# A change to a kernel

A Trainium2 kernel in raw Bass. Each change is traced through the code before it is run; then its result is given, and at the end why.

## The inputs

From the reference program:

~~~python
D_MODEL = 1024
BATCH = 1
SEQ = 2048
DEPTH = 1
CTX_LEN = 256
GRID_W = 64
W_LRU = D_MODEL // 2
W_POOL = D_MODEL // 4
W_CONF = D_MODEL // 4
W_MIX = W_LRU + W_POOL + W_CONF
LRU_HEADS = 8
LRU_HD = W_LRU // LRU_HEADS
LRU_CONV = 4
LRU_C = 8.0
POOL_WINDOWS = (2, 4, 8, 16)
POOL_GROUPS = len(POOL_WINDOWS)
POOL_GD = W_POOL // POOL_GROUPS
CONF_K = 31
IN_WIDTHS = (W_LRU, W_LRU, W_POOL, W_POOL, W_CONF, W_CONF, W_CONF)
N_IN = sum(IN_WIDTHS)
IN_SPLITS = tuple(int(v) for v in np.cumsum(IN_WIDTHS)[:-1])
EPS = 1e-6
LN_EPS = 1e-5
kernel_name = "hybrid_lru_pool_conformer_dit"
~~~

The reference program's inputs, by name, type and shape:

~~~text
x: float32 [1, 2048, 1024]
c: float32 [1, 1024]
ctx: float32 [1, 256, 1024]
c_ctx: float32 [1024]
w_mod: float32 [1, 1024, 3072]
b_mod: float32 [1, 3072]
g_pre: float32 [1, 1024]
w_in: float32 [1, 1024, 2304]
lru_conv_w: float32 [1, 4, 512]
lru_conv_b: float32 [1, 512]
lru_wa: float32 [1, 2, 8, 64, 64]
lru_ba: float32 [1, 2, 512]
lru_wx: float32 [1, 2, 8, 64, 64]
lru_bx: float32 [1, 2, 512]
lru_lambda: float32 [1, 2, 512]
pool_w: float32 [1, 4, 64, 64]
pool_scale: float32 [1, 256]
conf_dw: float32 [1, 31, 256]
conf_dw_b: float32 [1, 256]
conf_ln_g: float32 [1, 256]
conf_ln_b: float32 [1, 256]
conf_pw: float32 [1, 256, 256]
w_out: float32 [1, 1024, 1024]
g_post: float32 [1, 1024]
~~~

## The kernel

This version passes the check below. Parts that the changes do not touch are left out, as marked.

~~~python
import concourse.bass as bass
from concourse import mybir
from contextlib import ExitStack
P = 128
D = 1024
SEQ = 2048
CTX = 256
KD = D // P
CH = 512
NCH = SEQ // CH
TPC = CH // P
NT_IN = 18
V_LRU, G_LRU, V_POOL, G_POOL, V_CONF, GG_CONF, G_CONF = 0, 4, 8, 10, 12, 14, 16
N_LRU = 4
# ... lines 15 to 22 left out
PH = 8
EPS = 1e-6
LN_EPS = 1e-5
PAR = {}
# ... lines 27 to 33 stand in the diff
ORDER = [0, 1, 12, 14, 2, 13, 15, 3, 8, 9, 4, 5, 6, 7, 10, 11, 16, 17]
PROJECTIONS = [(o, c) for c in range(NCH) for o in (0, 1)] + [(o, c) for o in range(2, NT_IN - 2) for c in range(NCH)]
PROJECTIONS += [(16, 0), (16, 1), (17, 0), (17, 1), (16, 2), (17, 2), (16, 3), (17, 3)]
N_CU = N_LRU
# ... lines 38 to 52 left out
def unit_of(tile, chunk):
    return N_CU + UNITS.index((ORDER.index(tile), chunk))
# ... lines 55 to 60 left out
WIDE = range(N_CU + 2 * NCH, N_CU + GATES_AFTER[-1] + 1)
PU_BANK = [(0, 1, 6, 7)[U % 4] if U in WIDE else U % 2 for U in range(N_CU + len(UNITS))]
# ... lines 63 to 72 left out
def mixer_kernel(nc, x, ctx, par, w_mod, b_gate, g_post, w_in, gate_w, pool_w, conv_dw, conf_pw, w_out,
# ... lines 74 to 79 left out
    with es:
# ... lines 81 to 87 left out
            def take(self, name, shape, dt=f32):
                t = at(name, shape, self.off, dt)
                n = 4
                for v in shape[1:]:
                    n *= v
                self.off += (n + 31) // 32 * 32
                assert self.off <= self.limit, (name, self.off, self.limit)
                return t
        fixed = Area(base, end)
        x0 = fixed.off
        xTh = fixed.take("xTh", [P, KD, SEQ], f32r)
        xTl = fixed.take("xTl", [P, KD, SEQ], f32r)
        w0 = fixed.off
        wh = fixed.take("wh", [P, 2, KD, P], f32r)
        wl = fixed.take("wl", [P, 2, KD, P], f32r)
# ... lines 103 to 105 left out
        gacc = fixed.take("gacc", [P, D])
        onesk = fixed.take("onesk", [P, P])
        r0 = fixed.off
        wm = at("wm", [P, 8, KD, 256], x0)
        xg = at("xg", [P, KD, SEQ], x0 + 4 * KD * SEQ)
        wraw = at("wraw", [P, 2, KD, P], w0 + 4 * 2 * KD * P)
        c3 = (NCH - 1) * CH
        a2 = Area(r0, end)
        cbuf = a2.take("cbuf", [P, CTX // P, KD, P])
# ... lines 115 to 125 stand in the diff
        vbuf = a3.take("vbuf", [P, 2, 3 + CH])
        sph = a3.take("sph", [P, 2, CH], f32r)
# ... lines 128 to 134 left out
        MID_BYTES = a3.off - r0 - 4 * (CTX + SEQ)
# ... lines 136 to 143 left out
        xc0, mid0 = r0, r0 + 4 * (CTX + SEQ)
# ... lines 145 to 160 left out
        py = a4.take("py", [P, CH])
# ... lines 162 to 176 left out
        def z_cols(c):
            return slice(HALF + c % 2 * CH, HALF + c % 2 * CH + CH)
        a6 = Area(r0, end)
        xres = a6.take("xres", [P, 2, D])
        tout = a6.take("tout", [P, 2, D])
        sqj = a6.take("sqj", [P, D])
        gbc = a6.take("gbc", [P, D])
        gpo = a6.take("gpo", [P, D])
# ... lines 185 to 188 left out
        cs = col(0, 16)
# ... lines 190 to 192 left out
        sq2 = col(74, 8)
# ... lines 194 to 198 left out
        def par_col(name, i=0, n=1):
            return prm[:, PAR[name] + i:PAR[name] + i + n]
        bank = [es.enter_context(nc.psum_tensor(f"bank{i}", [P, CH], f32)) for i in range(8)]
        pu = [bank[b] for b in PU_BANK]
        gr = bank[2:4]
        gi_ = bank[4:6]
        tp = bank[4:8]
        junk = bank[2:4]
        lmu, lvar, lpo, pmb = bank[2], bank[3], bank[4:6], bank[6:8]
        ob = [bank[2:4], bank[4:6], bank[0:2], bank[6:8]]
        gob = bank[6:8]
        def sem(name):
# ... lines 211 to 220 stand in the diff
        s_tp, s_f, s_hh, s_hl = sem("transposed"), sem("modulated"), sem("hT_hi"), sem("hT_lo")
        s_wr, s_whi, s_wlo = [sem(f"w_raw_in{b}") for b in range(2)], sem("w_hi"), sem("w_lo")
        s_pu, s_ev = sem("unit_done"), sem("unit_evacuated")
        s_us = [sem(f"u_stored{b}") for b in range(U_SLOTS)]
        s_gz, s_gw, s_gwh, s_gwl = sem("gatew_zeroed"), sem("gatew_in"), sem("gatew_hi"), sem("gatew_lo")
        s_v, s_cv = [sem(f"v_in{b}") for b in range(2)], sem("convolved")
        s_sh, s_sl, s_pg, s_sig = sem("split_hi"), sem("split_lo"), sem("gates_done"), sem("sigmoids")
# ... lines 228 to 254 left out
        GROUPS = [("ctx", CTX // P)] + [(c, TPC) for c in range(NCH)]
        def tiles_before(g):
            return 0 if g == 0 else CTX // P + TPC * (g - 1)
        def group_cols(g):
            return (c3, c3 + CTX) if g == 0 else ((g - 1) * CH, g * CH)
        def rows(g, i, k0, k1):
            if g == 0:
                return cbuf[:, i, k0:k1, :]
            a = (g - 1) * CH + i * P
            return xg[:, k0:k1, a:a + P]
# ... lines 265 to 270 left out
        def slices(ap):
            return ap.rearrange("p (k j) -> p k j", j=P)
# ... lines 273 to 277 left out
        W_JOBS = [(t, early_w(t)) for t in range(4)] + [(ORDER[o], (wh[:, o % 2], wl[:, o % 2])) for o in range(2, NT_IN)]
        def w_raw(w):
            return ewraw[:, w - 2] if w in (2, 3) else wraw[:, w % 2]
# ... lines 281 to 296 left out
        rest = [("unit", n) for n in range(GATES_AFTER[-1] + 1, len(UNITS))]
# ... lines 298 to 315 left out
        TILES = [(c, i) for c in range(NCH) for i in range(TPC)]
# ... lines 317 to 325 left out
        def _(sp):
            sp.dma_start(prm[:], par).then_inc(s_par, 16)
            def load_rows(g):
                src = ctx if g == 0 else x[(g - 1) * CH:g * CH, :]
# ... lines 330 to 340 stand in the diff
                sp.dma_start(w_raw(w), w_in[W_JOBS[w][0]]).then_inc(s_wr[w % 2], 16)
            def store_out(n):
                sp.wait_ge(s_of, n + 1)
                if n + 1 < len(TILES):
                    sp.dma_start(out[n * P:(n + 1) * P, :], tout[:, n % 2, :]).then_inc(s_out[n % 2], 16)
                    return
                for h in range(2):
                    hs = slice(h * CH, (h + 1) * CH)
                    sp.wait_ge(s_of, n + 1 + h)
                    sp.dma_start(out[n * P:(n + 1) * P, hs], tout[:, n % 2, hs]).then_inc(s_out[n % 2], 16)
            for m in range(8):
                sp.dma_start(wm[:, m], w_mod[m]).then_inc(s_wm[m], 16)
                if m == 0:
# ... lines 354 to 372 stand in the diff
                if U < N_CU:
                    dst, src = uc_dram[U], ustage[:, U % U_SLOTS, 0:CTX]
# ... lines 375 to 382 left out
            def load_conv_w(j):
                if j >= 2:
                    sp.wait_ge(s_pu, N_CU + CONV_AT[j - 2] + 1)
                sp.dma_start(cwraw[:, j % 2], conv_dw[j]).then_inc(s_cwr[j % 2], 16)
            def load_conv_z(j):
                if j < Z_SLOTS:
                    sp.wait_ge(s_czero, 2)
                else:
                    sp.wait_ge(s_pu, N_CU + CONV_AT[j - Z_SLOTS] + 1)
                half, rows_ = divmod(j, P // GROUP_CH)
                for tile, dst in ((V_CONF + half, cz), (GG_CONF + half, cg)):
                    for c in range(NCH):
                        U = unit_of(tile, c)
# ... lines 396 to 398 left out
            def behind_unit(n):
                for o in range(2, NT_IN):
                    if n == LAST_OF[o - 2]:
                        load_w(o + 2)
# ... lines 403 to 405 left out
            def behind_store(n):
# ... lines 407 to 411 left out
                for j in range(N_CONV):
                    if n == (CONV_AT[j - Z_SLOTS] if j >= Z_SLOTS else CONV_AT[0] - 6 + j):
# ... lines 414 to 422 stand in the diff
            def load_item(n):
                c, k = ITEMS[n]
# ... lines 425 to 433 left out
                U = unit_of(gt, c)
# ... lines 435 to 437 left out
            def load_wo(k):
                if k == 0:
                    sp.wait_ge(s_pu, N_CU + HALF_DONE + 1)
                sp.dma_start(wo_raw(k), w_out[k * P:(k + 1) * P, :]).then_inc(s_wor[k], 16)
            for kind, n in TAIL:
                if kind == "item" and n + 3 < KD:
                    load_item(n + 3)
                if kind == "unit":
                    behind_unit(n)
                    store_u(N_CU + n)
# ... lines 448 to 468 left out
            sp.dma_start(posc2[:], pos_col).then_inc(s_p2c, 16)
            for kind, n in STAGE5:
                if kind == "item":
                    load_item(n)
                else:
# ... lines 474 to 476 left out
                    sp.dma_start(posr2[:, n % 2, :], pos_row[n // TPC, :, n % TPC, :]).then_inc(s_xr[n % 2], 16)
# ... lines 478 to 483 left out
        def _(pool):
# ... lines 485 to 487 left out
            g.memset(onesk[:], 1.0 / 256.0).then_inc(s_ones, 1)
            g.memset(ident[:], 0.0).then_inc(s_id, 1)
# ... lines 490 to 501 stand in the diff
                    idx = 8 * gi + k
                    pool.wait_ge(s_f, idx + 1)
# ... lines 504 to 521 stand in the diff
            g.memset(czl[:].bitcast(f32), 0.0).then_inc(s_czero, 1)
# ... lines 523 to 527 left out
            def load_v(p):
# ... lines 529 to 532 left out
                if c == "ctx":
                    pool.wait_ge(s_us[t % U_SLOTS], 16 * (t // U_SLOTS + 1))
                    g.dma_start(vbuf[:, p % 2, 2:2 + CTX], uc_dram[t]).then_inc(s_v[p % 2], 16)
                else:
                    a, b = max(c * CH - 2, 0), min((c + 1) * CH + 1, SEQ)
                    U = unit_of(V_LRU + t, NCH - 1)
# ... lines 539 to 542 left out
            def gate_w_hi(t):
# ... lines 544 to 548 left out
                for i, h in enumerate((slice(0, 64), slice(64, 128))):
# ... lines 550 to 572 left out
            def add_y(q):
# ... lines 574 to 576 left out
                for d, c in enumerate(step_chunks(s)):
                    pool.wait_ge(s_st, 2 * q + d + 1)
                    yc = yrow[:, c * CH:(c + 1) * CH]
                    g.tensor_tensor(out=yc, in0=yc, in1=Qb[:, d, :], op=ALU.add).then_inc(s_ya, 1)
# ... lines 581 to 588 left out
            def load_pool(n):
# ... lines 590 to 592 left out
                U = unit_of(V_POOL + i, NCH - 1)
# ... lines 594 to 648 left out
            def pool_sums(n):
                pool.wait_ge(s_pool, zero_waits(n))
                pool.wait_ge(s_pvi, 16 * (n + 1))
                if n == 0:
                    pool.wait_ge(s_pu, N_CU + CONV_AT[-1] + 1)
                h = slice(64, 128)
                g.tensor_tensor(out=pa[:, 0:W2 - 1], in0=pv[:, 0:W2 - 1], in1=pv[:, 1:W2], op=ALU.add).then_inc(s_pa, 1)
                pool.wait_ge(s_pa, n // 2 + 1)
                g.tensor_tensor(out=pb[h, 0:W2 - 3], in0=pa[h, 0:W2 - 3], in1=pa[h, 2:W2 - 1], op=ALU.add).then_inc(s_psm, 1)
# ... lines 658 to 669 left out
            def z_hi(n):
                c, k = ITEMS[n]
                pool.wait_ge(s_z, n + 1)
                if k == 0 and c < 2:
                    pool.wait_ge(s_pu, N_CU + (THREE_DONE if c == 0 else len(UNITS) - 1) + 1)
                if c >= 2 and k == 0:
                    pool.wait_ge(s_om, TPC * (c - 1))
                round_hi(xTh[:, k, z_cols(c)], yb[:, n % 3, :]).then_inc(s_zh, 1)
# ... lines 678 to 704 left out
            for kind, n in STAGE5:
                if kind == "item":
                    z_hi(n)
                else:
# ... lines 709 to 711 left out
                    g.tensor_tensor(out=xres[:, n % 2, 0:CH], in0=xres[:, n % 2, 0:CH], in1=posr2[:, n % 2, :],
                                    op=ALU.add).then_inc(s_xp, 1)
                    g.tensor_tensor(out=xres[:, n % 2, CH:D], in0=xres[:, n % 2, CH:D], in1=posc2[:],
                                    op=ALU.add).then_inc(s_xp, 1)
        @block.scalar
        def _(act):
            a = nc.scalar
            act.wait_ge(s_par, 16)
            a.activation(cs, par_col("c", 0, 16), ACT.Silu).then_inc(s_cs, 1)
            a.activation(lt[:, 0:8], par_col("lam", 0, 8), ACT.Abs).then_inc(s_el, 1)
            act.wait_ge(s_el, 1)
            a.activation(lt[:, 8:16], lt[:, 0:8], ACT.Exp, scale=-1.0).then_inc(s_el, 1)
            def w_hi(w):
                act.wait_ge(s_wr[w % 2], 16 * (w // 2 + 1))
                if w_slot_free(w):
                    act.wait_ge(s_pu, w_slot_free(w))
# ... lines 728 to 750 stand in the diff
                a.activation(rst[:, 0:n], ssq[:, 0:n], ACT.Sqrt, bias=epsc, scale=1.0 / D).then_inc(s_sd, 1)
            def modulate(gi, ks=range(KD)):
                n = GROUPS[gi][1] * P
                so = mo + (16 if gi == 0 else 0)
                for k in ks:
                    idx = 8 * gi + k
                    act.wait_ge(s_tp, idx + 1)
                    if idx >= 4:
                        act.wait_ge(s_hh, idx - 3)
                        act.wait_ge(s_hl, idx - 3)
                    a.activation(fbuf[:, idx % 4, 0:n], tp[idx % 4][:, 0:n], ACT.Identity,
                                 scale=col(so + k), bias=col(so + 8 + k)).then_inc(s_f, 1)
            def evac(U):
                act.wait_ge(s_pu, U + 1)
                if U >= U_SLOTS:
                    act.wait_ge(s_us[U % U_SLOTS], 16 * (U // U_SLOTS))
                o, c = UNITS[U - N_CU] if U >= N_CU else (None, None)
                if U < N_CU:
                    ins = a.activation(ustage[:, U % U_SLOTS, 0:CTX], pu[U][:, 0:CTX], ACT.Copy)
                elif o == "conv":
                    ins = a.activation(ustage[:, U % U_SLOTS, 0:NPH], pu[U][:, 0:NPH], ACT.Identity,
                                       bias=par_col("conf_dw_b", c))
                elif ORDER[o] in CONV_TILES:
                    ins = a.activation(phases(ustage[:, U % U_SLOTS, :], CH // PHASES), by_phase(pu[U][:]), ACT.Copy)
                else:
                    ins = a.activation(ustage[:, U % U_SLOTS, :], pu[U][:], ACT.Copy)
                ins.then_inc(s_ev, 1)
            def sigmoids(q):
                t, s = divmod(q, NCH + 1)
                n = CTX if s == 0 else CH
                act.wait_ge(s_pg, q + 1)
                for d in range(2):
                    r = gr[d][:, 0:n]
                    a.activation(r, r, ACT.Sigmoid, bias=par_col("lru_ba", 4 * d + t)).then_inc(s_sig, 1)
                for d in range(2):
                    if q:
                        act.wait_ge(s_st, 2 * (q - 1) + d + 1)
                    a.activation(Ib[:, d, 0:n], gi_[d][:, 0:n], ACT.Sigmoid,
                                 bias=par_col("lru_bx", 4 * d + t)).then_inc(s_sig, 1)
            def decays(q):
                t, s = divmod(q, NCH + 1)
                n = CTX if s == 0 else CH
# ... lines 793 to 801 left out
            def roots(q):
                s = q % (NCH + 1)
                n = CTX if s == 0 else CH
                for d in range(2):
                    act.wait_ge(s_m2, 2 * q + d + 1)
                    root = Qb[:, d, 0:n]
                    a.activation(root, root, ACT.Sqrt).then_inc(s_rt, 1)
# ... lines 809 to 812 left out
            def conv_w_hi(j):
                act.wait_ge(s_cwr[j % 2], 16 * (j // 2 + 1))
                if j >= 2:
                    act.wait_ge(s_pu, N_CU + CONV_AT[j - 2] + 1)
# ... lines 817 to 851 stand in the diff
                        w_hi(w)
# ... lines 853 to 855 left out
                evac(N_CU + n)
# ... lines 857 to 870 left out
            def pool_evac(m):
# ... lines 872 to 875 left out
                a.activation(pyo[:], pmb[m % 2][:], ACT.Copy, scale=par_col("pool_scale", i)).then_inc(s_pye, 1)
            def ln_squares(m):
                for i in range(2):
# ... lines 879 to 881 left out
                    a.activation(lq[:, i, :], lr[:, m % 2, i, :], ACT.Square).then_inc(s_lsq, 1)
# ... lines 883 to 887 left out
            def ln_swish(m):
                for i in range(2):
                    act.wait_ge(s_lzn, 2 * m + i + 1)
                    z = lr[:, m % 2, i, :]
                    a.activation(z, z, ACT.Silu, scale=par_col("ln_g", i),
                                 bias=par_col("ln_b", i)).then_inc(s_lsi, 1)
# ... lines 894 to 900 left out
            def out_weights_hi(k):
                act.wait_ge(s_wor[k], 16)
                if k == 0:
                    act.wait_ge(s_pu, N_CU + HALF_DONE + 1)
# ... lines 905 to 925 left out
            for kind, m in STAGE5:
                if kind == "item":
                    gate_silu(m)
                else:
# ... lines 930 to 932 left out
                    for h in range(2):
                        act.wait_ge(s_om, products(m, h))
                        a.activation(sqj[:, h * CH:(h + 1) * CH], ob[m % 4][h][:], ACT.Square,
                                     accum_out=ss2[:, h:h + 1]).then_inc(s_osq, 1)
                    act.wait_ge(s_oss, m + 1)
                    a.activation(rs2, ssum, ACT.Sqrt, bias=epsc, scale=1.0 / D).then_inc(s_ort, 1)
        @block.vector
        def _(dve):
            v = nc.vector
            chain = [0]
            def link(ins):
                chain[0] += 1
                ins.then_inc(s_dve, 1)
# ... lines 946 to 951 stand in the diff
            e, y, y2, sr = lt[:, 8:16], lt[:, 0:8], lt[:, 16:24], lt[:, 24:32]
            link(v.tensor_scalar(y2, e, 2.0, None, ALU.add))
# ... lines 954 to 956 left out
            link(v.tensor_scalar(sr, y2, 1.0 / 21.0, 1.0 / 19.0, ALU.mult, ALU.add))
            for j in range(17, 0, -2):
                link(v.tensor_tensor(out=sr, in0=sr, in1=y2, op=ALU.mult))
                link(v.tensor_scalar(sr, sr, 1.0 / j, None, ALU.add))
            link(v.tensor_tensor(out=sr, in0=sr, in1=y, op=ALU.mult))
            link(v.tensor_scalar(y, par_col("lam", 0, 8), -1.0, 0.0, ALU.mult, ALU.max))
            link(stt(sr, sr, 2.0, y, ALU.mult, ALU.add))
# ... lines 964 to 966 left out
            def w_lo(w):
# ... lines 968 to 982 stand in the diff
                for i in range(n):
                    r = rows(gi, i, 0, KD)
                    ins = v.tensor_scalar(r, r, rst[:, 4 + i:5 + i], None, ALU.mult)
                ins.then_inc(s_xh, 1)
            def lo_group(gi, ks=range(KD)):
                a, b = group_cols(gi)
                for k in ks:
                    idx = 8 * gi + k
                    dve.wait_ge(s_hh, idx + 1)
                    v.tensor_tensor(out=low_place(gi, k), in0=fbuf[:, idx % 4, 0:b - a],
                                    in1=xTh[:, k, a:b].bitcast(f32), op=ALU.subtract).then_inc(s_hl, 1)
# ... lines 994 to 1000 stand in the diff
                for s, off in ((0, mo), (1, mo + 16)):
                    link(stt(col(off, 8), m[:, s, 8:16], 1.0, par_col("b_mod", 8, 8), ALU.add, ALU.add))
                    link(v.tensor_tensor(out=col(off, 8), in0=col(off, 8), in1=par_col("g_pre", 0, 8), op=ALU.mult))
                    link(v.tensor_tensor(out=col(off + 8, 8), in0=m[:, s, 0:8], in1=par_col("b_mod", 0, 8), op=ALU.add))
                v.memset(carry, 0.0).then_inc(s_sc, 1)
            first, second = range(0, KD // 2), range(KD // 2, KD)
# ... lines 1007 to 1032 stand in the diff
                    v.tensor_tensor(out=gwl[h, :, h], in0=gwr[h], in1=gwh[h, :, h].bitcast(f32),
                                    op=ALU.subtract).then_inc(s_gwl, 1)
            def conv(p):
                t, j = divmod(p, NCH + 1)
                c = PIECES[j]
                n = CTX if c == "ctx" else CH
# ... lines 1039 to 1047 left out
                w = [par_col("conv_w", 4 * t + i) for i in range(4)]
                link(v.tensor_scalar(dst, vb[:, 0:n], w[0], par_col("conv_b", t), ALU.mult, ALU.add))
                link(stt(dst, vb[:, 1:1 + n], w[1], dst, ALU.mult, ALU.add))
                link(stt(dst, vb[:, 2:2 + n], w[2], dst, ALU.mult, ALU.add))
                stt(dst, vb[:, 3:3 + n], w[3], dst, ALU.mult, ALU.add).then_inc(s_cv, 1)
                dve.wait_ge(s_cv, p + 1)
            def one_minus_a2(q):
                n = CTX if q % (NCH + 1) == 0 else CH
                for d in range(2):
                    dve.wait_ge(s_exp, 2 * q + d + 1)
                    stt(Qb[:, d, 0:n], Qb[:, d, 0:n], 1.0, gr[d][:, 0:n], ALU.add, ALU.mult).then_inc(s_m2, 1)
            def scans(q):
                t, s = divmod(q, NCH + 1)
                n = CTX if s == 0 else CH
# ... lines 1062 to 1094 left out
            def gate_sum(m):
# ... lines 1096 to 1101 left out
                stt(acc, wgp[:, k, :], cs[:, 2 * k:2 * k + 1], acc, ALU.mult, ALU.add).then_inc(s_ga, 1)
# ... lines 1103 to 1143 left out
            def pool_diff(n):
# ... lines 1145 to 1147 left out
                else:
                    W2, up, add = CH + 2 * PH, slice(64, 128), ALU.add
# ... lines 1150 to 1217 left out
            for h in range(2):
                hs = slice(h * CH, (h + 1) * CH)
                link(stt(gbc[:, hs], gob[h][:], 256.0, gbc[:, hs], ALU.mult, ALU.add))
# ... lines 1221 to 1226 left out
            for kind, n in STAGE5:
                if kind == "item":
                    z_item(n)
                else:
                    if n >= 2:
                        dve.wait_ge(s_out[n % 2], 16 * (n // 2))
                    for h in range(2):
                        hs = slice(h * CH, (h + 1) * CH)
                        dve.wait_ge(s_osq, 2 * n + h + 1)
                        if h:
                            v.tensor_tensor(out=ssum, in0=ss2[:, 0:1], in1=ss2[:, 1:2], op=ALU.add).then_inc(s_oss, 1)
# ... lines 1238 to 1244 left out
                    for cols in ((slice(0, CH), slice(CH, D)) if last else (slice(0, D),)):
                        stt(tout[:, n % 2, cols], tout[:, n % 2, cols], rr2, xres[:, n % 2, cols],
                            ALU.mult, ALU.add).then_inc(s_of, 1)
        @block.tensor
        def _(pe):
            mm = nc.tensor.matmul
            def mm3(out, wh_, wl_, xh_, xl_, first, last):
# ... lines 1252 to 1271 stand in the diff
                    pe.wait_ge(s_id, 2)
                for k in ks:
                    idx = 8 * gi + k
                    if idx >= 4:
                        pe.wait_ge(s_f, idx - 3)
                    for i in range(GROUPS[gi][1]):
# ... lines 1278 to 1290 stand in the diff
                    pe.wait_ge(s_cwlo, c + 1)
                    pe.wait_ge(s_czl, c + 1)
                    pe.wait_ge(s_ev, evacuations_before(U))
                    for m in range(SHIFTS):
                        ins = mm3(pu[U][:, 0:NPH], cwh[:, c % 2, m, :], cwl[:, c % 2, m, :], czh[:, c % Z_SLOTS, m:m + NPH],
                                  czl[:, c % Z_SLOTS, m:m + NPH], m == 0, m == SHIFTS - 1)
                    ins.then_inc(s_pu, 1)
# ... lines 1298 to 1306 stand in the diff
                if s == 0:
                    pe.wait_ge(s_gwl, 2 * t + 2)
# ... lines 1309 to 1314 left out
                    b = gi_[m // 2] if m % 2 else gr[m // 2]
                    ins = mm3(b[:, 0:n], gwh[:, m, :], gwl[:, m, :], sph[:, d, 0:n], spl[:, d, 0:n], True, True)
# ... lines 1317 to 1338 stand in the diff
                if q < STEPS and GATES_AFTER[q] == n:
                    gates(q)
                    q += 1
            assert q == STEPS
            def gate_row():
                pe.wait_ge(s_ga, KD)
                pe.wait_ge(s_pye, 2 * NCH)
                for h in range(2):
                    mm(gob[h][:], onesk[:], gacc[:, h * CH:(h + 1) * CH], start=True, stop=True).then_inc(s_gmm, 1)
            for kind, n in TAIL:
                if kind == "unit":
                    unit(n)
                    if n == THREE_DONE:
                        gate_row()
                if kind == "mu":
# ... lines 1354 to 1359 left out
                    for i in range(2):
                        ins = mm(lmu[:], onesk[:], la[:, i, :], start=(i == 0), stop=(i == 1))
                    ins.then_inc(s_mu, 1)
                if kind == "var":
# ... lines 1364 to 1366 left out
                    for i in range(2):
                        ins = mm(lvar[:], onesk[:], lq[:, i, :], start=(i == 0), stop=(i == 1))
# ... lines 1369 to 1395 left out
            pe.wait_ge(s_ev, N_CU + len(UNITS))
# ... lines 1397 to 1428 left out
        return np.concatenate([np.sin(ang), np.cos(ang)], axis=-1).astype(np.float32)
    row = enc(np.arange(SEQ) // 64).reshape(NCH, TPC, P, D // 2).transpose(0, 2, 1, 3)
    return np.ascontiguousarray(row), enc(np.arange(P) % 64)
def pool_edges():
    import numpy as np
    e = np.ones((P, 2, 2, PH), np.float32)
    for i, h, w in ((0, 0, 2), (0, 1, 4), (1, 0, 8), (1, 1, 16)):
        for t in range(PH):
            e[64 * h:64 * h + 64, i, 0, t] = w / min(w, t + w // 2)
            back = PH - t
            e[64 * h:64 * h + 64, i, 1, t] = w / min(w, back + w // 2)
    return e.reshape(P, 32)
def banded(w):
    import numpy as np
    out = np.zeros((N_CONV, GROUP_CH, PHASES, SHIFTS, GROUP_CH, PHASES), w.dtype)
# ... lines 1444 to 1452 left out
def kernel(**inputs):
    import numpy as np
# ... lines 1455 to 1457 left out
    a = {k: np.asarray(v) for k, v in inputs.items()}
    def cols(v):
        return v.reshape(-1, P).T
    c2 = np.stack([a["c"][0].reshape(KD, P), a["c_ctx"].reshape(KD, P)], axis=1).reshape(2 * KD, P).T
    par = np.concatenate([
        c2, cols(a["b_mod"][0, :2 * D]), cols(a["g_pre"][0]), cols(a["lru_ba"][0]), cols(a["lru_bx"][0]),
# ... lines 1464 to 1470 stand in the diff
    cw = a["conf_pw"][0].reshape(2, P, 2, P).transpose(1, 0, 2, 3).reshape(P, 4, P)
    pos_row, pos_col = position_tables()
    arrays = {
        "x": a["x"][0], "ctx": a["ctx"][0], "par": par,
        "w_mod": a["w_mod"][0].reshape(KD, P, 12, 256).transpose(2, 1, 0, 3),
        "b_gate": a["b_mod"][0, 2 * D:], "g_post": a["g_post"][0],
        "w_in": a["w_in"][0].reshape(KD, P, NT_IN, P).transpose(2, 1, 0, 3),
        "gate_w": gw, "pool_w": pw, "conv_dw": banded(a["conf_dw"][0]), "conf_pw": cw, "w_out": a["w_out"][0],
        "pos_row": pos_row, "pos_col": pos_col,
    }
    nc = bacc.Bacc("TRN2", target_bir_lowering=False, num_devices=1, dynamic_dma_scratch_size=4096)
    f32 = mb.dt.float32
    feed, args = {}, []
    for name, v in arrays.items():
        v = np.ascontiguousarray(v)
        feed[f"in_{name}"] = v
        args.append(nc.dram_tensor(f"in_{name}", v.shape, mb.dt.from_np(v.dtype), kind="ExternalInput").ap())
    for name, shape in (("u", (NT_IN, P, SEQ)), ("uc", (N_LRU, P, CTX)), ("cv", (N_CONV, P, NPH)), ("y", (KD, P, SEQ))):
        args.append(nc.dram_tensor(f"scratch_{name}", shape, f32, kind="Internal").ap())
    args.append(nc.dram_tensor("out_0", (SEQ, D), f32, kind="ExternalOutput").ap())
    mixer_kernel(nc, *args)
    r = run_bass_kernel_spmd(nc, [feed], core_ids=[0])
    return r.results[0]["out_0"].reshape(1, SEQ, D)
~~~

## The check

Each version is built for the chip and then run in the instruction-level simulator with its race detector on. The run must end, and the outputs must be finite and agree with the reference within bounds. A version can fail by a data race, a semaphore race, a deadlock, NaN or inf, wrong values, a read of memory that it has not written, or a refusal by the build. The simulator fills memory that was never written with NaN and refuses most reads of bytes that still belong to an earlier tile. The race detector takes semaphore waits and drains, with what follows from them, as order. Queue order serves between TensorE's matmuls and transposes, except in the row-tile case below; on another engine it does not order a compute instruction's write after an earlier compute instruction's read, whatever the distance. It also counts as data races, when nothing orders them, two engines on one PSUM bank and 32-partition quadrant, reads included; two matmuls from different row tiles of one tiling mode into one bank and quadrant; and two Pool instructions in which different Q7 cores both read or both write the same 16 partitions, the cores being counted from each operand's start partition. A wait on an engine's compute instruction covers its earlier compute instructions. Most reads of SBUF or PSUM bytes last written under another tensor's name are refused, padding included.

## Change 1, to the kernel above

~~~diff
--- before.py
+++ after.py
@@ -27,7 +27,7 @@
 _n = 0
 for _name, _w in (("c", 16), ("b_mod", 16), ("g_pre", 8), ("lru_ba", 8), ("lru_bx", 8), ("lam", 8),
                   ("conv_w", 16), ("conv_b", 4), ("pool_scale", 2), ("conf_dw_b", N_CONV),
-                  ("ln_g", 2), ("ln_b", 2), ("pool_edge", 32)):
+                  ("ln_g", 2), ("ln_b", 2), ("pool_edge", 32), ("sel", 2)):
     PAR[_name] = _n
     _n += _w
 N_PAR = _n
@@ -115,11 +115,12 @@
         hcl = a2.take("hcl", [P, KD, CTX], f32r)
         ewraw = at("ewraw", [P, 2, KD, P], a2.off)
         ewl = a2.take("ewl", [P, 2, KD, P], f32r)
-        posr = a2.take("posr", [P, TPC, CH])
+        posr = [a2.take(f"posr{b}", [P, TPC, CH]) for b in range(2)]
         posc = a2.take("posc", [P, CH])
         fbuf = a2.take("fbuf", [P, 4, CH])
         ident = a2.take("ident", [P, P])
-        mrow = a2.take("mrow", [2, 2 * D])
+        mrow = a2.take("mrow", [P, 2 * D])
+        csw = a2.take("csw", [P, KD, 32])
         a3 = Area(r0, end)
         xc = a3.take("xc", [P, CTX + SEQ])
         yrow = a3.take("yrow", [P, SEQ])
@@ -211,10 +212,11 @@
             return es.enter_context(nc.semaphore(name))
         s_par, s_id, s_posc = sem("params_in"), sem("ident_ready"), sem("poscol_in")
         s_wm = [sem(f"wmod_in{m}") for m in range(8)]
+        s_csw = sem("padded_c")
         s_mrow, s_modT = sem("mod_rows"), sem("mod_turned")
         s_cs, s_mod, s_sc, s_kl = sem("silu_c"), sem("mod_psum"), sem("scales_ready"), sem("lru_consts")
         s_xin = [sem(f"x_in{g}") for g in range(NCH + 1)]
-        s_pr, s_pad, s_pcd = sem("posrow_in"), sem("posrow_added"), sem("poscol_added")
+        s_pr, s_pad, s_pcd = [sem(f"posrow_in{b}") for b in range(2)], sem("posrow_added"), sem("poscol_added")
         s_sqh, s_ssum, s_el = sem("squares_half"), sem("square_sums"), sem("exp_lam")
         s_oss = sem("out_square_sum")
         s_sq, s_sd, s_xh = sem("squares"), sem("rms_root"), sem("xhat_ready")
@@ -330,11 +332,11 @@
                 for i in range(GROUPS[g][1]):
                     sp.dma_start(rows(g, i, 0, KD), src[i * P:(i + 1) * P, :].rearrange("p (k j) -> p k j", j=P)).then_inc(s_xin[g], 16)
             def load_pos(g):
-                if g >= 2:
-                    sp.wait_ge(s_pad, TPC * (g - 1))
-                sp.dma_start(posr[:], pos_row[g - 1]).then_inc(s_pr, 16)
+                if g >= 3:
+                    sp.wait_ge(s_pad, TPC * (g - 2))
+                sp.dma_start(posr[g % 2][:], pos_row[g - 1]).then_inc(s_pr[g % 2], 16)
             def load_w(w):
-                if w >= 2:
+                if w >= 4:
                     sp.wait_ge(s_wlo, w - 1)
                 if w_slot_free(w):
                     sp.wait_ge(s_pu, w_slot_free(w))
@@ -354,19 +356,18 @@
                     load_w(0)
                 if m == 1:
                     load_rows(0)
-                if m == 3:
+                if m == 5:
                     load_w(1)
-                if m == 5:
-                    load_rows(1)
-                    load_pos(1)
-                    sp.dma_start(posc[:], pos_col).then_inc(s_posc, 16)
             load_w(2)
+            sp.dma_start(posc[:], pos_col).then_inc(s_posc, 16)
+            load_rows(1)
+            load_pos(1)
+            load_w(3)
             load_rows(2)
             load_pos(2)
             load_rows(3)
-            load_w(3)
+            load_pos(3)
             load_rows(4)
-            load_pos(3)
             def store_u(U):
                 sp.wait_ge(s_ev, U + 1)
                 o, c = UNITS[U - N_CU] if U >= N_CU else (None, None)
@@ -414,9 +415,8 @@
                         load_conv_z(j)
             for U in range(N_CU):
                 store_u(U)
+            load_pos(4)
             for n in range(GATES_AFTER[-1] + 1):
-                if n == 0:
-                    load_pos(4)
                 behind_unit(n)
                 store_u(N_CU + n)
                 behind_store(n)
@@ -490,12 +490,6 @@
             pool.wait_ge(s_id, 1)
             g.affine_select(out=ident[:], in_=ident[:], compare_op=ALU.not_equal, fill=1.0, base=0,
                             pattern=[[-1, P]], channel_multiplier=1).then_inc(s_id, 1)
-            def add_rows(gi):
-                pool.wait_ge(s_xin[gi], 16 * TPC)
-                pool.wait_ge(s_pr, 16 * gi)
-                for i in range(TPC):
-                    r = rows(gi, i, 0, KD // 2)
-                    g.tensor_tensor(out=r, in0=r, in1=slices(posr[:, i, :]), op=ALU.add).then_inc(s_pad, 1)
             def hi_group(gi, ks=range(KD)):
                 a, b = group_cols(gi)
                 for k in ks:
@@ -504,18 +498,8 @@
                     if gi == NCH and k == 0:
                         pool.wait_ge(s_pu, N_CU)
                     round_hi(xTh[:, k, a:b], fbuf[:, idx % 4, 0:b - a]).then_inc(s_hh, 1)
-            first, second = range(0, KD // 2), range(KD // 2, KD)
-            add_rows(1)
-            hi_group(0)
-            hi_group(1, first)
-            add_rows(2)
-            hi_group(1, second)
-            add_rows(3)
-            for gi in range(2, NCH + 1):
-                hi_group(gi, first)
-                if gi + 2 <= NCH:
-                    add_rows(gi + 2)
-                hi_group(gi, second)
+            for gi in range(NCH + 1):
+                hi_group(gi)
             pool.wait_ge(s_hl, 8 * (NCH + 1))
             g.memset(gwh[:].bitcast(f32), 0.0).then_inc(s_gz, 1)
             g.memset(gwl[:].bitcast(f32), 0.0).then_inc(s_gz, 1)
@@ -728,23 +712,19 @@
                 if w in (2, 3):
                     act.wait_ge(s_mod, 8)
                 a.activation(W_JOBS[w][1][0], w_raw(w), ACT.Copy).then_inc(s_whi, 1)
-            def squares(gi):
-                for i in range(GROUPS[gi][1]):
+            def squares(gi, h, tiles):
+                for i in tiles:
                     T = tiles_before(gi) + i
+                    done = s_sq if h else s_sqh
                     if gi == 0:
-                        if i == 0:
-                            act.wait_ge(s_xin[0], 16 * (CTX // P))
+                        act.wait_ge(s_xin[0], 16 * (CTX // P))
                     else:
-                        act.wait_ge(s_pad, TPC * (gi - 1) + i + 1)
-                        act.wait_ge(s_pcd, TPC * (gi - 1) + i + 1)
+                        act.wait_ge(s_pcd if h else s_pad, TPC * (gi - 1) + i + 1)
+                        act.wait_ge(s_ssum, gi)
                     if T:
-                        act.wait_ge(s_sq, T)
-                        act.wait_ge(s_sqh, T)
-                    if i == 0 and gi:
-                        act.wait_ge(s_ssum, gi)
-                    for h, done in ((0, s_sqh), (1, s_sq)):
-                        a.activation(slices(junk[h][:]), rows(gi, i, 4 * h, 4 * h + 4), ACT.Square,
-                                     accum_out=sq2[:, 2 * i + h:2 * i + h + 1]).then_inc(done, 1)
+                        act.wait_ge(done, T)
+                    a.activation(slices(junk[h][:]), rows(gi, i, 4 * h, 4 * h + 4), ACT.Square,
+                                 accum_out=sq2[:, 2 * i + h:2 * i + h + 1]).then_inc(done, 1)
             def root(gi):
                 act.wait_ge(s_ssum, gi + 1)
                 n = GROUPS[gi][1]
@@ -817,35 +797,37 @@
                 a.activation(cwh[:, j % 2], cwraw[:, j % 2], ACT.Copy).then_inc(s_cwhi, 1)
             first, second = range(0, KD // 2), range(KD // 2, KD)
             w_hi(0)
-            squares(0)
+            for h in range(2):
+                squares(0, h, range(CTX // P))
             root(0)
             w_hi(1)
-            squares(1)
-            root(1)
+            w_hi(2)
             act.wait_ge(s_sc, 1)
             modulate(0)
-            w_hi(2)
+            squares(1, 1, range(TPC))
+            evac(0)
+            w_hi(3)
+            squares(1, 0, range(TPC))
+            evac(1)
+            root(1)
+            evac(2)
             modulate(1, first)
-            evac(0)
+            evac(3)
             modulate(1, second)
-            w_hi(3)
-            squares(2)
-            evac(1)
+            for h in (1, 0):
+                squares(2, h, range(TPC))
             root(2)
-            evac(2)
-            evac(3)
             for gi in range(1, NCH + 1):
-                if gi < NCH:
-                    modulate(gi + 1, first)
-                if gi + 2 <= NCH:
-                    squares(gi + 2)
-                    root(gi + 2)
                 evac(N_CU + 2 * gi - 2)
                 if gi < NCH:
-                    modulate(gi + 1, second)
-                if gi == NCH:
+                    modulate(gi + 1)
+                else:
                     w_hi(4)
                 evac(N_CU + 2 * gi - 1)
+                if gi + 2 <= NCH:
+                    for h in (1, 0):
+                        squares(gi + 2, h, range(TPC))
+                    root(gi + 2)
             def unit_side(n):
                 for w in range(5, len(W_JOBS)):
                     if n == w_split_at(w):
@@ -946,6 +928,10 @@
                 dve.wait_ge(s_dve, chain[0])
             def stt(out, in0, sc, in1, op0, op1):
                 return v.scalar_tensor_tensor(out=out, in0=in0, scalar=sc, in1=in1, op0=op0, op1=op1)
+            v.memset(csw[:], 0.0).then_inc(s_csw, 1)
+            dve.wait_ge(s_csw, 1)
+            dve.wait_ge(s_cs, 1)
+            v.tensor_copy(csw[:, :, 0:2], cs.rearrange("p (k s) -> p k s", s=2)).then_inc(s_csw, 1)
             v.memset(epsc, EPS).then_inc(s_kl, 1)
             v.memset(lnepsc, LN_EPS).then_inc(s_kl, 1)
             dve.wait_ge(s_el, 2)
@@ -968,15 +954,21 @@
                 dve.wait_ge(s_whi, w + 1)
                 h, l = W_JOBS[w][1]
                 v.tensor_tensor(out=l, in0=w_raw(w), in1=h.bitcast(f32), op=ALU.subtract).then_inc(s_wlo, 1)
-            def add_cols(gi):
+            def add_cols(gi, tiles=range(TPC)):
                 dve.wait_ge(s_xin[gi], 16 * TPC)
                 dve.wait_ge(s_posc, 16)
-                for i in range(TPC):
+                for i in tiles:
                     r = rows(gi, i, KD // 2, KD)
                     v.tensor_tensor(out=r, in0=r, in1=slices(posc[:]), op=ALU.add).then_inc(s_pcd, 1)
+            def add_rows(gi):
+                dve.wait_ge(s_pr[gi % 2], 16 * ((gi + 1) // 2))
+                for i in range(TPC):
+                    r = rows(gi, i, 0, KD // 2)
+                    v.tensor_tensor(out=r, in0=r, in1=slices(posr[gi % 2][:, i, :]), op=ALU.add).then_inc(s_pad, 1)
             def normalise(gi):
                 n = GROUPS[gi][1]
                 dve.wait_ge(s_sq, tiles_before(gi) + n)
+                dve.wait_ge(s_sqh, tiles_before(gi) + n)
                 v.tensor_tensor(out=ssq[:, 0:n], in0=sq2[:, 0:2 * n:2], in1=sq2[:, 1:2 * n:2], op=ALU.add).then_inc(s_ssum, 1)
                 dve.wait_ge(s_sd, gi + 1)
                 link(v.reciprocal(rst[:, 4:4 + n], rst[:, 0:n]))
@@ -994,7 +986,7 @@
             def mod_rows(blocks):
                 for m in blocks:
                     dve.wait_ge(s_mod, 2 * m + 2)
-                    v.tensor_copy(mrow[:, m * CH:(m + 1) * CH], bank[4 + m][0:2, :]).then_inc(s_mrow, 1)
+                    v.tensor_copy(mrow[:, m * CH:(m + 1) * CH], bank[4 + m][:]).then_inc(s_mrow, 1)
             def scales():
                 dve.wait_ge(s_modT, 4)
                 m = bank[0][:, 0:32].rearrange("p (m s) -> p s m", s=2)
@@ -1007,26 +999,29 @@
             w_lo(0)
             normalise(0)
             w_lo(1)
-            mod_rows((0, 1))
-            add_cols(1)
+            mod_rows(range(4))
+            scales()
+            w_lo(2)
+            lo_group(0, first)
+            add_cols(1, range(0, 2))
+            lo_group(0, second)
+            add_cols(1, range(2, 4))
+            add_rows(1)
+            w_lo(3)
             normalise(1)
-            mod_rows((2, 3))
-            scales()
-            lo_group(0)
-            w_lo(2)
             lo_group(1, first)
             add_cols(2)
             lo_group(1, second)
-            w_lo(3)
+            add_rows(2)
             normalise(2)
-            add_cols(3)
             for gi in range(2, NCH + 1):
                 lo_group(gi, first)
                 if gi < NCH:
+                    add_cols(gi + 1)
+                lo_group(gi, second)
+                if gi < NCH:
+                    add_rows(gi + 1)
                     normalise(gi + 1)
-                if gi + 2 <= NCH:
-                    add_cols(gi + 2)
-                lo_group(gi, second)
             def gate_w_lo(t):
                 for i, h in enumerate((slice(0, 64), slice(64, 128))):
                     dve.wait_ge(s_gwh, 2 * t + i + 1)
@@ -1252,20 +1247,26 @@
                 mm(out, wh_, xh_, start=first, stop=False)
                 mm(out, wh_, xl_, start=False, stop=False)
                 return mm(out, wl_, xh_, start=False, stop=last)
-            pe.wait_ge(s_cs, 1)
-            for m in range(8):
+            pe.wait_ge(s_csw, 2)
+            def mod_product(m):
                 pe.wait_ge(s_wm[m], 16)
                 for k in range(KD):
-                    ins = mm(bank[4 + m // 2][0:2, (m % 2) * 256:(m % 2) * 256 + 256], cs[:, 2 * k:2 * k + 2],
-                             wm[:, m, k, :], start=(k == 0), stop=(k == KD - 1))
+                    strip = slice(32 * (k % 4), 32 * (k % 4) + 32)
+                    ins = mm(bank[4 + m // 2][strip, (m % 2) * 256:(m % 2) * 256 + 256], csw[:, k, :], wm[:, m, k, :],
+                             start=(k < 4), stop=(k >= 4))
                 ins.then_inc(s_mod, 1)
-            pe.wait_ge(s_id, 2)
+            def mod_turn(m):
+                pe.wait_ge(s_mrow, m + 1)
+                for mt in range(4 * m, 4 * m + 4):
+                    ins = mm(bank[0][:, 2 * mt:2 * mt + 2], mrow[:, mt * P:(mt + 1) * P], par_col("sel", 0, 2), start=True, stop=True)
+                ins.then_inc(s_modT, 1)
+            pe.wait_ge(s_par, 16)
             for m in range(4):
-                pe.wait_ge(s_mrow, m + 1)
-                for j in range(4):
-                    mt = 4 * m + j
-                    ins = nc.tensor.transpose(bank[0][:, 2 * mt:2 * mt + 2], mrow[:, mt * P:(mt + 1) * P], ident[0:2, 0:2])
-                ins.then_inc(s_modT, 1)
+                mod_product(2 * m)
+                mod_product(2 * m + 1)
+                if m:
+                    mod_turn(m - 1)
+            mod_turn(3)
             def transposes(gi, ks=range(KD)):
                 pe.wait_ge(s_xh, gi + 1)
                 if gi == 0:
@@ -1278,13 +1279,17 @@
                         ins = nc.tensor.transpose(tp[idx % 4][:, i * P:(i + 1) * P],
                                                   rows(gi, i, k, k + 1)[:, 0, :], ident[:])
                     ins.then_inc(s_tp, 1)
-            def project(U, h, l, xh, xl, n):
+            def project(U, h, l, xh, xl, n, low_from=None, half_way=None):
                 if evacuations_before(U):
                     pe.wait_ge(s_ev, evacuations_before(U))
                 for k in range(KD):
+                    if low_from is not None:
+                        pe.wait_ge(s_hl, low_from + k + 1)
+                    if half_way is not None and k == KD // 2:
+                        half_way()
                     ins = mm3(pu[U][:, 0:n], h[:, k, :], l[:, k, :], xh[:, k], xl[:, k], k == 0, k == KD - 1)
                 ins.then_inc(s_pu, 1)
-            def unit(n):
+            def unit(n, half_way=None):
                 o, c = UNITS[n]
                 if o == "conv":
                     U = N_CU + n
@@ -1298,9 +1303,9 @@
                     return
                 w = w_job_of(o)
                 pe.wait_ge(s_wlo, w + 1)
-                pe.wait_ge(s_hl, 8 * (c + 2))
                 cols = slice(c * CH, (c + 1) * CH)
-                project(N_CU + n, wh[:, o % 2], wl[:, o % 2], xTh[:, :, cols], xTl[:, :, cols], CH)
+                project(N_CU + n, wh[:, o % 2], wl[:, o % 2], xTh[:, :, cols], xTl[:, :, cols], CH,
+                        8 * (c + 1) if n < 2 * NCH and o == 0 else None, half_way)
             def gates(q):
                 t, s = divmod(q, NCH + 1)
                 n = CTX if s == 0 else CH
@@ -1317,22 +1322,22 @@
                 ins.then_inc(s_pg, 1)
             first, second = range(0, KD // 2), range(KD // 2, KD)
             transposes(0)
-            transposes(1, first)
             pe.wait_ge(s_sc, 1)
-            pe.wait_ge(s_hl, 8)
             for U in range(N_CU):
                 pe.wait_ge(s_wlo, U + 1)
                 h, l = early_w(U)
-                project(U, h, l, xTh[:, :, c3:c3 + CTX], hcl[:], CTX)
-                if U == 0:
-                    transposes(1, second)
-            for gi in range(1, NCH + 1):
+                project(U, h, l, xTh[:, :, c3:c3 + CTX], hcl[:], CTX, 0 if U == 0 else None)
+            transposes(1)
+            unit(0)
+            unit(1)
+            transposes(2)
+            for gi in range(2, NCH + 1):
+                unit(2 * gi - 2)
                 if gi < NCH:
                     transposes(gi + 1, first)
-                unit(2 * gi - 2)
-                if gi < NCH:
-                    transposes(gi + 1, second)
-                unit(2 * gi - 1)
+                    unit(2 * gi - 1, lambda: transposes(gi + 1, second))
+                else:
+                    unit(2 * gi - 1)
             q = 0
             for n in range(2 * NCH, GATES_AFTER[-1] + 1):
                 unit(n)
@@ -1464,7 +1469,8 @@
         cols(a["lru_lambda"][0]), cols(a["lru_conv_w"][0].reshape(4, N_LRU, P).transpose(1, 0, 2)),
         cols(a["lru_conv_b"][0]), cols(a["pool_scale"][0]),
         np.repeat(a["conf_dw_b"][0].reshape(N_CONV, GROUP_CH), PHASES, axis=1).T,
-        cols(a["conf_ln_g"][0]), cols(a["conf_ln_b"][0]), pool_edges()], axis=1)
+        cols(a["conf_ln_g"][0]), cols(a["conf_ln_b"][0]), pool_edges(),
+        np.eye(32, 2, dtype=np.float32)[np.arange(P) % 32]], axis=1)
     gw = np.stack([a["lru_wa"][0], a["lru_wx"][0]], axis=1)
     gw = gw.reshape(2, 2, N_LRU, 2, 64, 64).transpose(2, 3, 4, 0, 1, 5).reshape(N_LRU, P, 4, 64)
     pw = a["pool_w"][0].reshape(2, 2, 64, 64).transpose(1, 2, 0, 3)
~~~

### Trace

1. The diff, hunk by hunk.
 - `PAR`: adds `sel` (2 columns).
 - `a2`: two `posr` buffers, `mrow` becomes `[P, 2*D]`, new `csw` `[P, 8, 32]`.
 - Semaphores: new `s_csw`; `s_pr` becomes a pair.
 - SP: `load_pos` goes by parity and waits from g = 3. `load_w` waits on `s_wlo` only from w = 4. The order of loads changes.
 - Pool: `add_rows` goes away; `hi_group` runs straight through.
 - ACT: `squares(gi, h, tiles)`; new order of `w_hi`, `modulate`, `evac`, `root`.
 - DVE: fills `csw`, takes over `add_rows`, has a new order; `mod_rows` copies 128 partitions.
 - PE: `mod_product` in four 32-partition strips, `mod_turn` by matmul with `sel`, `project` with `low_from` and `half_way`, new places of the `transposes` among the units.
 - Host: `np.eye(32, 2)[np.arange(P) % 32]` appended to `par`.

2. Host and `sel`. `pool_edges()` gives 32 columns and `sel` follows, as in `PAR`. Partition p has a one in column 0 if p % 32 = 0 and in column 1 if p % 32 = 1. The shapes agree.

3. Space. `a2` grows by 8 KiB (second `posr`) and 1 KiB (`csw`). `mrow` already cost 8 KiB per partition, since a smaller partition count reserves the same bytes. Lines 103 to 105 and the value of `end` are left out, so no total can be formed.

4. `mod_product`. For k = 0..3, `start` is true in strips 0, 32, 64, 96; for k = 4..7 the same strips accumulate. Does a `first_mm` clear another open group? The Trainium skill's PSUM page limits the clear to the bank and the quadrants written, and each strip is one quadrant. The next m in the same bank uses the other 256 columns, and the earlier m has finished accumulating; only bits are cleared. All have K = 128, so one row tile. Rows 2..31 of a strip are zero through `csw`'s memset, so all 128 partitions are written before `mod_rows` reads them.

5. `csw` order. The memset raises `s_csw` to 1, DVE waits for it and for `s_cs`, the copy raises it to 2, and PE waits for 2. Column 2k + s matches `c2`. This access is closed.

6. `mod_turn`. It sums the strips with `sel`: out[j, s] = sum over p of mrow[p, j] sel[p, s], which is the wanted turned row. It waits `s_mrow` at m + 1, and PE's `s_par` wait covers `prm`. Bank 0 is read by `scales` after `s_modT` 4, and PE waits `s_sc` before unit 0. `transposes(0)` writes banks 4..7 after `mod_turn(3)` has waited for `s_mrow` 4, so DVE's reads are done.

7. `posr` and `s_pr`. g = 1, 2, 3, 4 use buffers 1, 0, 1, 0; DVE waits 16, 16, 32, 32 on the matching semaphore. g = 3 loads after `s_pad` 4, that is after `add_rows(1)` which had waited for 16 on `s_pr[1]`; g = 4 after `s_pad` 8. So no two loads on one of these semaphores are in flight together. `add_rows` lost its `s_xin` wait, but `add_cols(gi)` comes earlier on DVE and has it.

8. `load_w` and `s_wr`. The line is `sp.dma_start(w_raw(w), ...).then_inc(s_wr[w % 2], 16)`, and `s_wr` still has two members. The removed wait was `sp.wait_ge(s_wlo, w - 1)` for w = 2 and 3. Buffers: w = 0, 1 use `wraw[:, 0]`, `wraw[:, 1]`; w = 2, 3 use `ewraw[:, 0]`, `ewraw[:, 1]`. So the buffers do not need that wait.
 Do the semaphores? Load 0 and load 2 both add 16 to `s_wr[0]`; loads 1 and 3 both add 16 to `s_wr[1]`. Formerly load 2 followed `s_wlo` ≥ 1, which follows `w_hi(0)`, which had passed `s_wr[0]` ≥ 16; load 3 followed `s_wlo` ≥ 2 likewise.
 Now SP issues `load_w(0)` at m = 0, `load_w(1)` at m = 5, and `load_w(2)` after the m loop. The printed `load_rows` and `load_w` put no other wait between them, apart from `w_slot_free(w)`.

9. Can `w_slot_free(2)` supply the order? Its body is left out. If it were at least 1, ACT's `w_hi(2)`, now ahead of `modulate(0)`, would wait for `s_pu` ≥ 1. Early unit 0 needs `s_hl` from `modulate(0)`, so ACT would never move. It is therefore zero, or the kernel deadlocks.
 With zero, ACT's `act.wait_ge(s_wr[0], 16)` for w = 0 can be met by increments of load 2 while load 0 is unfinished. The Trainium skill's DMA page says completion is not FIFO per issuing engine, and that two DMAs in flight on one semaphore can pass a wait before the first has landed. The same holds for load 1 and load 3: `load_w(3)` follows `load_w(2)`, the `posc` load, `load_rows(1)` and `load_pos(1)`, none of which waits. This is a semaphore race; in consequence the read of `wraw` by `w_hi(0)` is unordered as well.

10. `squares`. h = 0 waits `s_sqh` at T and h = 1 waits `s_sq` at T, each before rewriting its own junk bank; `s_ssum` at gi protects `sq2`. `normalise` now waits for both counters. Closed.

11. Progress. DVE runs `w_lo(2)` before `lo_group(0)`, and ACT does `w_hi(2)` before `modulate(0)`. `add_rows(1)` comes ahead of `w_lo(3)`, and `squares(1, 0)` follows `w_hi(3)`. `transposes(1)` follows early unit 3, which needs `s_wlo` 4 and evacuations 0 and 1, both before `root(1)`. In a middle trip, gi = 2, `modulate(3)` needs `transposes(3, second)` inside `unit(3)`, whose bank is freed by earlier `evac`s. The last trip has no transposes. SP's `load_pos(3)` waits for `add_rows(1)`, whose data were loaded before it. No cycle appears.

12. `low_from`. For o = 0 at chunk c, the k waits end at 8(c + 1) + 8 = 8(c + 2), the former value; the o = 1 unit follows on the same queue. At c = 3 this is 40, all groups. `half_way` transposes write banks 4..7 while the unit accumulates in bank 0 or 1, so neither disturbs the other.

13. Weighing. The fault met first is `s_wr[0]` ≥ 16 in `w_hi(0)`, with loads 0 and 2 unordered on that semaphore; the pair 1 and 3 repeats it. It follows from issue without a wait, so it should be reported on any schedule. The data race on `wraw` is its consequence and ranks second. The modulation rewrite and the new queue orders appear sound. The forecast is a failure by a semaphore race.

Verdict before the run: it fails with a semaphore race (chance of passing: 12 in 100).

### Result

The version failed with a semaphore race.

~~~text
SemaphoreRace: Activation (I-1637) waits for semaphore $138 w_raw_in0 >= 16, which can be met by SP (I-124) (incremented it to 16) and also by SP (I-135) (incremented it to 32): on hardware the wait may pass after either.
~~~

## Trying a fix

Steps 8 and 9 found this: $138 `w_raw_in0` is `s_wr[0]`, and I-124 and I-135 (to 16 and 32) are loads 0 and 2. Each second load must follow the first one's wait in `w_hi`; `s_whi` >= w - 1 supplies that, for loads 1 and 3 too.

~~~diff
--- before.py
+++ after.py
@@ -339,4 +339,6 @@
                 if w >= 4:
                     sp.wait_ge(s_wlo, w - 1)
+                elif w >= 2:
+                    sp.wait_ge(s_whi, w - 1)
                 if w_slot_free(w):
                     sp.wait_ge(s_pu, w_slot_free(w))
~~~

Load 2 now follows the copy of `w_hi(0)`, and load 3 that of `w_hi(1)`, so their increments come after the waits for 16. Both copies need only loads issued earlier on SP, so no cycle is added and `s_wlo` still gates only w >= 4. No count or space changes. What remains is a second fault hidden behind the first, in the reordered queues or the unseen space total; a pass is likely. Chance of passing: 81 in 100.

The patched version passed the check.

The run confirms that the semaphore race is gone; the patched version was not run on a chip. The patch cures the fault with more order than the buffers need: load 2 is held until `w_hi(0)` is done, load 3 until `w_hi(1)`, which stands behind `root(0)`, and the SP loads behind them are held too. Part of the overlap opened by `if w >= 4:` is given up. The pair of loads 1 and 3 is ordered by the same line without a message of its own. Whether it raced depends on `w_slot_free(3)`, whose body is left out.

## Why change 1 failed

The rule: an increment that a wait did not count is safe when it is ordered after the wait, or after the increments that the wait counted. Before the change, `s_wlo` at `w - 1` gave the first order, since each low split follows its `w_hi`. The Trainium skill's DMA page gives the chip's side: two DMAs in flight on one semaphore can fill the count before the first has landed, seen on trn2 as stale reads. A chip could therefore let `w_hi(0)` read an incomplete `wraw` (not run on one).

The trace in hindsight. The forecast was right, and steps 8 and 9 decided it. Step 9 treats the left-out body of `w_slot_free` by argument: a nonzero value for w = 2 would stall `w_hi(2)` before `modulate(0)`; the message fits zero. That argument does not reach w = 3: `w_hi(3)` stands behind `evac(0)`, so a value of 1 there would not deadlock, and load 3 would then already be ordered after `w_hi(1)` through `s_pu` and `modulate(0)`. The step's claim that loads 1 and 3 race as well therefore rests on left-out lines, and no message reports it.

The pass of the patched version settles, for the simulator, the doubts of steps 3 (space), 4 to 7 and 10 to 12, since the patch leaves those lines alone, though it holds SP longer. The second fault named, the unordered read of `wraw`, came from the same semaphore and is not reported for the patched version.

To carry over. When a change removes a wait so that DMA loads into separate buffers can run ahead, check that the loads now in flight together do not also share a completion semaphore on which a wait counts only the earlier one; if they do, give each its own, or order the later load's increments after the wait on the earlier one, or after the increments which that wait counts.
